# A change to a kernel

A Trainium2 kernel in Tile. Each change is traced through the code before it is run; then its result is given, and at the end why.

## The inputs

From the reference program:

~~~python
D_MODEL = 2048
BATCH = 1
SEQ = 256
DEPTH = 1
SSM_WIDTH = D_MODEL // 2
SSM_GROUP = 16
SSM_GROUPS = SSM_WIDTH // SSM_GROUP
SSM_STATE = 64
DT_MIN = 0.001
DT_MAX = 0.1
ATTN_HEADS = 8
HEAD_DIM = 128
ATTN_WIDTH = ATTN_HEADS * HEAD_DIM
MOBA_BLOCK = 256
MOBA_TOPK = 3
Q_BLOCK = 128
REL_BUCKETS = 32
REL_MAX_DIST = 128
D_FF = 4 * D_MODEL
N_MOD = 6
EPS = 1e-6
NEG_INF = -1e30
IN_WIDTH = SSM_WIDTH + 3 * ATTN_WIDTH + 2 * D_MODEL
kernel_name = "hybrid_s5_moba_gated_block"
_drawn_inputs = setup_inputs
def setup_inputs(seed: int = 0) -> dict:
    key = jax.random.key(seed)
    ks = jax.random.split(key, 24)
    f32 = jnp.float32
    nrm = lambda k, shape, s: jax.random.normal(k, shape, f32) * s
    n_idx = jnp.arange(SSM_STATE, dtype=f32)
    a_re = -0.5 + nrm(ks[4], (DEPTH, SSM_GROUPS, SSM_STATE), 0.01)
    a_im = math.pi * n_idx + nrm(ks[5], (DEPTH, SSM_GROUPS, SSM_STATE), 0.01)
    log_dt = jax.random.uniform(ks[6], (DEPTH, SSM_GROUPS), f32,
                                math.log(DT_MIN), math.log(DT_MAX))
    return {
        "x": nrm(ks[0], (BATCH, SEQ, D_MODEL), 1.0),
        "c": nrm(ks[1], (BATCH, D_MODEL), 1.0),
        "rel_bias": nrm(ks[2], (REL_BUCKETS, ATTN_HEADS), 0.5),
        "w_ada": nrm(ks[3], (DEPTH, D_MODEL, N_MOD * D_MODEL), 0.5 * D_MODEL ** -0.5),
        "b_ada": nrm(ks[7], (DEPTH, N_MOD * D_MODEL), 0.02),
        "norm_mix_g": 1.0 + nrm(ks[8], (DEPTH, D_MODEL), 0.02),
        "w_in": nrm(ks[9], (DEPTH, D_MODEL, IN_WIDTH), D_MODEL ** -0.5),
        "ssm_a_re": a_re,
        "ssm_a_im": a_im,
        "ssm_log_dt": log_dt,
        "ssm_b_re": nrm(ks[10], (DEPTH, SSM_GROUPS, SSM_STATE, SSM_GROUP), (2 * SSM_GROUP) ** -0.5),
        "ssm_b_im": nrm(ks[11], (DEPTH, SSM_GROUPS, SSM_STATE, SSM_GROUP), (2 * SSM_GROUP) ** -0.5),
        "ssm_c_re": nrm(ks[12], (DEPTH, SSM_GROUPS, SSM_GROUP, SSM_STATE), (2 * SSM_STATE) ** -0.5),
        "ssm_c_im": nrm(ks[13], (DEPTH, SSM_GROUPS, SSM_GROUP, SSM_STATE), (2 * SSM_STATE) ** -0.5),
        "ssm_d": nrm(ks[14], (DEPTH, SSM_WIDTH), 1.0),
        "w_glu": nrm(ks[15], (DEPTH, SSM_WIDTH, SSM_WIDTH), SSM_WIDTH ** -0.5),
        "b_glu": nrm(ks[16], (DEPTH, SSM_WIDTH), 0.02),
        "w_proj_ssm": nrm(ks[17], (DEPTH, SSM_WIDTH, D_MODEL), SSM_WIDTH ** -0.5),
        "w_proj_attn": nrm(ks[18], (DEPTH, ATTN_WIDTH, D_MODEL), ATTN_WIDTH ** -0.5),
        "w_out": nrm(ks[19], (DEPTH, D_MODEL, D_MODEL), D_MODEL ** -0.5),
        "norm_mlp_g": 1.0 + nrm(ks[20], (DEPTH, D_MODEL), 0.02),
        "w_ff1": nrm(ks[21], (DEPTH, D_MODEL, D_FF), D_MODEL ** -0.5),
        "w_ff2": nrm(ks[22], (DEPTH, D_FF, D_MODEL), D_FF ** -0.5),
        "norm_final_g": 1.0 + nrm(ks[23], (D_MODEL,), 0.02),
    }
def setup_inputs(seed=0):
    import zlib
    import numpy as np
    out = dict(_drawn_inputs(seed))
    spreads = {}
    factors = {'rel_bias': 3.412,
     'norm_mix_g': 8.0,
     'ssm_a_re': 64.0,
     'ssm_a_im': 64.0,
     'ssm_log_dt': 64.0,
     'ssm_b_re': 64.0,
     'ssm_b_im': 64.0,
     'ssm_c_re': 64.0,
     'ssm_c_im': 64.0,
     'w_glu': 2.732,
     'b_glu': 64.0,
     'norm_mlp_g': 6.184,
     'norm_final_g': 8.323}
    for name, (base, spread) in spreads.items():
        noise = np.random.default_rng([zlib.crc32(name.encode()), seed]).standard_normal(out[name].shape)
        drawn = base * np.exp(spread * noise) if base else spread * noise
        out[name] = __import__('jax').numpy.asarray(drawn.astype(out[name].dtype))
    for name, factor in factors.items():
        out[name] = (out[name] * factor).astype(out[name].dtype)
    return out
~~~

## The kernel

This version passes the check below. Parts that the changes do not touch are left out, as marked.

~~~python
import math
from contextlib import ExitStack, nullcontext
import numpy as np
import concourse.bacc as bacc
import concourse.bass as bass
import concourse.tile as tile
from concourse import mybir
from concourse.bass_utils import run_bass_kernel_spmd as _run
from concourse.masks import make_identity
F32 = mybir.dt.float32
F32R = mybir.dt.float32r
I32 = mybir.dt.int32
# ... lines 13 to 15 left out
P = 128
S = 256
D = 2048
KT = D // P
# ... lines 20 to 29 left out
PI2 = float(np.float32(np.round((2 * math.pi - PI1) * 2.0 ** 20) / 2.0 ** 20))
PI3 = 2 * math.pi - PI1 - PI2
SIN2PI = 2.0 * math.pi * (1.0 - 2.0 ** -21)
GELU_A = math.sqrt(0.044715)
GELU_B = math.sqrt(2.0 / math.pi)
VL = 383
# ... lines 36 to 49 stand in the diff
RS2 = .8
SEGS = ((2, 0, 2), (3, 0, 4), (4, 0, 4), (0, 2, 6), (1, 2, 6), (2, 2, 8), (3, 4, 8), (4, 4, 10), (0, 6, 10),
        (1, 6, 12), (2, 8, 12), (3, 8, 14), (4, 10, 16), (3, 14, 16), (0, 10, 16), (1, 12, 16), (2, 12, 16))
XP = ((0, 4), (4, 8), (8, 12), (12, 14), (14, 16))
RAT = 1.5
RSS = .43
# ... lines 56 to 59 left out
NB = 10
# ... lines 61 to 69 left out
class Kern:
    def __init__(self, ctx, tc, a, out):
        self.tc, self.nc, self.a, self.out = tc, tc.nc, a, out
        e = ctx.enter_context
        self.cp = e(tc.tile_pool(name="cp", bufs=1))
        self.big = e(tc.tile_pool(name="big", bufs=1))
        self.wp = e(tc.tile_pool(name="wp", bufs=3))
        self.ps = e(tc.tile_pool(name="ps", bufs=1, space=bass.MemoryType.PSUM))
        self.dr = e(tc.tile_pool(name="dr", bufs=1, space=bass.MemoryType.DRAM))
        self.lanes = {}
        self.early = True
        self.sown = self.seed = None
        self.pool8 = None
        self.last = self.gate = self.hgate = self.agate = None
        self.gates = []
        self.done = []
    def hot(self):
        return self.tc.high_priority(offset=HOT)
    def bank(self, name):
        return self.ps.tile([P, 512], F32, name=name, tag="mm", bufs=5)
    def four(self, name):
        if self.pool8 is None:
            return [self.bank(f"{name}{b}") for b in range(4)]
        self.pool8 = not self.pool8
        n = 1 if self.pool8 else 4
        return [(self.bank if b >= 4 - n else self.aux)(f"{name}{b}") for b in range(4)]
    def aux(self, name):
        return self.ps.tile([P, 512], F32, name=name, tag="ax", bufs=3)
    def tmp(self, name):
        return self.bank(name) if self.early else self.aux(name)
    def slot(self, tag, shape, dt=F32, name=None):
        return self.big.tile(shape, dt, name=name or tag, tag=tag, bufs=1)
    def a2(self, name):
        self.ahl = self.slot("AHL", [P, KT, 2, S], F32R, name=name)
        self.ah, self.al = self.ahl[:, :, 0, :], self.ahl[:, :, 1, :]
    def after(self, ins=None):
        return self.tc.issue_after(ins.ins) if ins else nullcontext()
    def pin(self, ins):
        return self.tc.keep_in_program_order(ins)
# ... lines 109 to 115 stand in the diff
                ln[0].pop(0)()
    def flush(self, *names):
        for n in names or list(self.lanes):
            while self.lanes[n][0]:
                self.lanes[n][0].pop(0)()
    def load(self, src, kt, c0):
        w = self.wp.tile([P, 1024], F32, name="wraw", tag="wraw", bufs=7)
        with self.after(self.last if self.early else None):
            self.last = self.nc.sync.dma_start(w, src[kt * P:(kt + 1) * P, c0:c0 + 1024])
        return w
    def split(self, hi, lo, src):
        with self.after(self.hgate):
            h = self.nc.scalar.copy(hi, src)
        with self.after(self.gate):
            s = self.nc.vector.tensor_sub(lo, src, hi.bitcast(F32))
# ... lines 131 to 137 stand in the diff
                if homes and n in homes:
                    hi, lo = homes[n]()
                else:
                    hi = self.wp.tile([P, 1024], F32R, name="whi", tag="whi", bufs=4)
                    lo = self.wp.tile([P, 1024], F32R, name="wlo", tag="wlo", bufs=4)
                self.gate, self.hgate = self.gates.pop(0) if self.gates else (None, None)
                self.split(hi, lo, w)
                self.gate = self.hgate = None
            yield kt, hi, lo
            self.step()
    def seeded(self, name, seeds):
        if self.sown:
            banks, self.sown = self.sown, None
            return banks
        banks = self.four(name)
        for bank, (old, view) in zip(banks, seeds or ()):
            with self.hot():
                self.seed = self.nc.scalar.copy(view(bank), old)
        return banks
    def tile_t(self, banks, hi, lo, xh, xl, first, last, turn=None, blks=range(8)):
        nc = self.nc
        for blk in blks:
            o = banks[blk // 2][:, (blk % 2) * S:(blk % 2 + 1) * S]
            c = slice(blk * P, (blk + 1) * P)
            with self.after(turn):
                nc.tensor.matmul(o, hi[:, c], xh, start=first and blk % 2 == 0, stop=False, skip_group_check=True)
            nc.tensor.matmul(o, hi[:, c], xl, start=False, stop=False, skip_group_check=True)
            self.mm = nc.tensor.matmul(o, lo[:, c], xh, start=False, stop=last, skip_group_check=True)
    def gemm_t(self, src, kts, c0, xh, xl, koff=0, mid=None, seeds=None, pre=None):
        banks = self.seeded("pt", seeds)
        n = len(kts)
        for i, (kt, hi, lo) in enumerate(self.stream(src, kts, c0)):
            turn = pre(kt) if pre else None
            if mid and i == n // 2:
                mid()
            self.tile_t(banks, hi, lo, xh[:, kt - koff, :], xl[:, kt - koff, :], not seeds and i == 0, i == n - 1, turn)
        return banks
    def gemm_2(self, src, kts, c0s, xh, xl, pre):
        banks = [[self.bank(f"pt{b}") for b in range(4)], [self.aux(f"pu{b}") for b in range(3)]]
        for i, (kt, hi, lo) in enumerate(self.stream(src, kts, c0s)):
            x, y, last = xh[:, kt, :], xl[:, kt, :], i >= 2 * len(kts) - 2
            self.tile_t(banks[i % 2], hi, lo, x, y, i < 2, last, blks=range(6 if i == 1 else 8))
            if i == 0:
                mm = self.mm
            if i == 1:
                pre((mm, self.mm))
                banks[1].append(self.bank("pu3"))
                self.tile_t(banks[1], hi, lo, x, y, True, last, blks=range(6, 8), turn=self.mm)
        return banks
    def stream2(self, src, kts, c0):
        for k0 in kts[::2]:
            with self.tc.high_priority(offset=OFF):
                w = self.wp.tile([P, 1024], F32, name="wraw", tag="wraw", bufs=7)
                self.last = self.nc.sync.dma_start(
                    w.rearrange("p (k n) -> p k n", k=2),
                    src[k0 * P:(k0 + 2) * P, c0:c0 + 512].rearrange("(k p) n -> p k n", p=P))
                hi = self.wp.tile([P, 1024], F32R, name="whi", tag="whi", bufs=4)
                lo = self.wp.tile([P, 1024], F32R, name="wlo", tag="wlo", bufs=4)
                self.gate, self.hgate = self.gates.pop(0) if self.gates else (None, None)
                self.split(hi, lo, w)
                self.gate = self.hgate = None
            yield k0, hi, lo
            self.step()
    def gemm_w(self, src, kts, c0, x2):
        nc = self.nc
        banks = self.four("pw")
        n = len(kts) // 2
        for i, (k0, hi, lo) in enumerate(self.stream2(src, kts, c0)):
            for b in range(4):
                c = [slice(k * 512 + b * P, k * 512 + (b + 1) * P) for k in range(2)]
                for k in range(2):
                    nc.tensor.matmul(banks[b], hi[:, c[k]], x2[:, k0 + k].rearrange("p h s -> p (h s)"),
                                     start=i + k == 0, stop=False, skip_group_check=True)
                for k in range(2):
                    self.mm = nc.tensor.matmul(banks[b][:, 0:S], lo[:, c[k]], x2[:, k0 + k, 0, :], start=False,
                                               stop=i == n - 1 and k == 1, skip_group_check=True)
        return banks
    def homes(self, at, tags):
# ... lines 216 to 226 left out
    def gemm_h(self, src, kts, c0, xh, xl, homes, tail, side=3, turns=((), ())):
        nc = self.nc
        banks = [self.bank(f"pn{b}") for b in range(4)]
        n = len(kts)
        def dot(t, s, i, kt, hi, lo):
            at = [z for j, z in turns[t] if i >= j][-1:]
            o, tk, c = banks[t * 2 + s], slice(t * P, (t + 1) * P), slice(s * 512, (s + 1) * 512)
            with self.after(self.turned[at[0]] if at else last):
                nc.tensor.matmul(o, xh[:, kt, tk], hi[:, c], start=i == 0, stop=False)
            nc.tensor.matmul(o, xl[:, kt, tk], hi[:, c], start=False, stop=False)
            self.mm = nc.tensor.matmul(o, xh[:, kt, tk], lo[:, c], start=False, stop=i == n - 1)
        held, last = [], None
        for i, unit in enumerate(self.stream(src, kts, c0, homes)):
            if i == n - tail - 2:
                self.lanes["ada"][1] = 0.0
            for t in range(2):
                if t and i >= n - tail:
                    held.append((i,) + unit)
                    continue
# ... lines 246 to 256 left out
    def gemm_e(self, src, kts, c0, xh, xl, homes, koff):
        nc = self.nc
        n = len(kts)
        def dot(o, t, c, i, kt, hi, lo, last=None):
            tk, kx = slice(t * P, (t + 1) * P), kt - koff
            with self.after(last):
                nc.tensor.matmul(o, xh[:, kx, tk], hi[:, c], start=i == 0, stop=False)
            nc.tensor.matmul(o, xl[:, kx, tk], hi[:, c], start=False, stop=False)
            self.mm = nc.tensor.matmul(o, xh[:, kx, tk], lo[:, c], start=False, stop=i == n - 1)
        first = [(self.bank("pe0"), slice(0, 512)), (self.aux("pe1"), slice(512, 1024))]
        held = []
        for i, unit in enumerate(self.stream(src, kts, c0, homes)):
            held.append((i,) + unit)
            for o, c in first:
                dot(o, 0, c, *held[-1])
        last = self.mm
        yield first
        then = []
        for name, c in (("pe2", slice(0, 512)), ("pe3", slice(512, 768)), ("pe4", slice(768, 1024))):
            o = (self.aux(name) if name == "pe3" else self.bank(name))[:, 0:c.stop - c.start]
            for u in held:
                dot(o, 1, c, *u, last=last)
            then.append((o, c))
        yield then
    def gemm_n(self, src, kts, c0, xh, xl, koff=0, tail=1, seeds=None, pre=None):
        nc = self.nc
        banks = self.seeded("pn", seeds)
        n = len(kts)
        held, prev = [], None
        for i, unit in enumerate(self.stream(src, kts, c0)):
            u = (i,) + unit
            held.append(u)
            turn = pre(unit[0]) if pre else None
            for t in range(2):
                if t and n - tail <= i < n - 1:
                    continue
                tk = slice(t * P, (t + 1) * P)
                for s in range(2):
                    o = banks[t * 2 + s]
                    c = slice(s * 512, (s + 1) * 512)
                    for q, kt, hi, lo in held if t else [u]:
                        kx = kt - koff
                        with self.after(prev if tail > 1 and i == n - 1 and t + s else turn):
                            nc.tensor.matmul(o, xh[:, kx, tk], hi[:, c], start=q == 0 and not seeds, stop=False,
                                             skip_group_check=bool(seeds))
                            nc.tensor.matmul(o, xl[:, kx, tk], hi[:, c], start=False, stop=False,
                                             skip_group_check=bool(seeds))
                            self.mm = last = nc.tensor.matmul(o, xh[:, kx, tk], lo[:, c], start=False, stop=q == n - 1,
# ... lines 305 to 309 left out
    def wide(self, *tags):
        out = []
        for tag in tags:
            n = {"VT": 4, "QT": 4}.get(tag, 2)
            t = self.slot(tag, [P, n, 1024], name="w" + tag)
            out += [t[:, i] for i in range(n)]
        return out
# ... lines 317 to 323 stand in the diff
                with self.after(self.last):
                    self.last = nc.sync.dma_start(w, self.a["wa0"][kt, j, i])
                ws.append(w.rearrange("p (k n) -> p k n", k=8))
        for j in (1, 0):
            p = bank[:, P * j:P * (j + 1)]
            with self.after(turns[1 - j]):
# ... lines 330 to 336 left out
            with self.after(self.root):
                self.scopy = nc.scalar.copy(acc, p)
            pc = bank[:, 256 + j:257 + j]
            self.adac = nc.tensor.matmul(pc, acc, self.ones[:, 0:1], start=True, stop=True, skip_group_check=True)
            with self.after(behind):
                dones[j](pc)
    def ada_two(self, dones):
        nc = self.nc
        st = {}
        own = self.wide("VT", "QT")
        def load(j, i):
            w = st[j, i] = own.pop(0)
            with self.after(self.last):
                self.last = nc.sync.dma_start(w, self.a["wa1"][j, i])
        def total(j, i):
            w = st.pop((j, i)).rearrange("p (k n) -> p k n", k=4)
            if i == 0 and j == 1:
                st["p"] = self.bank("adap")
            p = st["p"][:, 0:256]
            with self.after(self.mm):
# ... lines 357 to 360 left out
            if i == 3:
                acc = self.s4[:, 768 + 256 * j:1024 + 256 * j]
                with self.hot():
                    nc.scalar.copy(acc, p)
# ... lines 365 to 371 left out
    def ada_job(self, vec, k0, n, done):
        nc, v = self.nc, self.nc.vector
        pc = self.cp.tile([P, 2 * n], F32, name="pc", tag=f"pc{n}", bufs=3)
        st = {}
        def load(i):
            w = st[i] = self.wp.tile([P, 1024], F32, name="wraw", tag="wraw", bufs=7)
            r0 = vec * D + (k0 + i // 2) * P
            with self.after(self.last):
                ld = nc.sync.dma_start(w, self.a["wat"][r0:r0 + P, (i % 2) * 1024:(i % 2 + 1) * 1024])
            if self.early:
                self.last = ld
        def total(i):
            w = st.pop(i)
            with self.after(self.agate or (None if self.early else self.done[-1][0])):
                v.scalar_tensor_tensor(w, w, 1.0, self.cb[:, (i % 2) * 1024:(i % 2 + 1) * 1024], op0=OP.mult,
                                       op1=OP.mult, accum_out=pc[:, i:i + 1])
            if i == 2 * n - 1:
                s = self.cp.tile([P, n], F32, name="pcs", tag=f"pcs{n}", bufs=2)
                v.tensor_add(s, pc[:, 0::2], pc[:, 1::2])
                done(s)
# ... lines 392 to 399 left out
    def cb_part(self, i, gate=None):
        p = self.aux("adab")
        for k in range(4):
            self.nc.tensor.transpose(p[:, k * P:(k + 1) * P], self.rc[:, 4 * i + k:4 * i + k + 1].to_broadcast([P, P]),
                                     self.ident)
        with self.after(gate):
            self.nc.scalar.copy(self.cb[:, 512 * i:512 * i + 512], p)
    def ada_bcast(self, cols, dst, gate=None):
        p = self.aux("adab")
        for i in range(4):
            with self.after(gate):
                self.nc.tensor.transpose(p[:, i * P:(i + 1) * P], cols[:, i:i + 1].to_broadcast([P, P]), self.ident)
        self.nc.scalar.copy(dst, p)
    def col(self, name, n):
        return self.cp.tile([P, n], F32, name=name, tag=name)
    def consts(self):
# ... lines 416 to 427 left out
        self.id2 = self.col("id2", 64)
        v.tensor_add(self.id2, self.ident[:, 0:64], self.ident[:, 64:128])
# ... lines 430 to 432 left out
    def rows(self):
        nc, a = self.nc, self.a
        self.cols = self.col("cols", 136)
        nc.gpsimd.dma_start(self.cols, a["cols"])
        self.gmix = self.cols[:, 0:16]
        self.gmlp = self.cols[:, 16:32]
        self.bglu = self.cols[:, 32:40]
        self.bada = [self.cols[:, 40 + 16 * i:56 + 16 * i] for i in range(6)]
    def load_x(self):
        self.x = self.slot("X16", [P, 2, D], name="x")
        def piece(t, c):
            with self.after(None if self.early else self.last):
                self.nc.sync.dma_start(self.x[:, t, c], self.a["x"][0, t * P:(t + 1) * P, c])
        return [lambda t=t, c=c: piece(t, slice(c, c + 1024)) for c in (0, 1024) for t in range(2)]
    def rstd(self, ss, n, name, base=None):
# ... lines 448 to 451 left out
        nc.vector.tensor_scalar(v, ss, 1.0 / D, EPS if base is None else base, op0=OP.mult, op1=OP.add)
# ... lines 453 to 458 left out
    def rest(self, parts, name):
        b = self.col(name, 1)
        self.nc.vector.reduce_sum(b, parts, axis=AX.X)
        self.nc.vector.tensor_scalar(b, b, 1.0 / D, EPS, op0=OP.mult, op1=OP.add)
        return b
    def norm1(self):
        nc, v = self.nc, self.nc.vector
        x = self.x
        p = self.bank("ss")[:, 0:S]
        jk = self.slot("S1", [P, KT, S], name="junk")
        for i, (k0, k1) in enumerate(XP):
            sq = nc.scalar.activation(jk[:, k0:k1], x[:, k0:k1], AF.Square)
            m = (k1 - k0) // 2
            v.tensor_add(jk[:, k0:k0 + m], jk[:, k0:k0 + m], jk[:, k0 + m:k1])
            for k in range(k0, k0 + m):
                with self.after(self.bv if i == 3 else None):
                    nc.tensor.matmul(p, self.ones, jk[:, k], start=k == 0, stop=k1 == KT and k == k0 + m - 1)
# ... lines 476 to 481 left out
        nc.scalar.copy(sb, p)
        q = self.bank("sst")
# ... lines 484 to 486 left out
        q = self.bank("rb")
        for t in range(2):
            nc.tensor.transpose(q[:, t * P:(t + 1) * P], r[:, t:t + 1].to_broadcast([P, P]), self.ident)
# ... lines 490 to 492 left out
    def scale_x(self, kts):
        x = self.x[:, kts[0]:kts[-1] + 1, :]
        self.nc.vector.tensor_mul(x, x, self.R[:, None, :].to_broadcast([P, len(kts), S]))
    def make_h0(self, kt, A, B):
        nc, v = self.nc, self.nc.vector
        h = self.big.tile([P, 2, S], F32, name="htmp", tag="htmp", bufs=1)
        a, b, x = A[:, kt:kt + 1], B[:, kt:kt + 1], self.x[:, kt, :]
        hh = nc.scalar.activation(self.ah[:, kt, :], x, AF.Identity, scale=a, bias=b)
        v.tensor_scalar(h[:, 0], x, a, b, op0=OP.mult, op1=OP.add)
        self.h0 = (v.tensor_sub(self.al[:, kt, :], h[:, 0], self.ah[:, kt, :].bitcast(F32)), hh)
        self.done.append(self.h0)
    def make_h1(self, kts, A, B):
        nc, v = self.nc, self.nc.vector
        for ks in self.pairs(kts):
            o = slice(ks[0], ks[-1] + 1)
            h = self.big.tile([P, 2, S], F32, name="htmp", tag="htmp", bufs=1)
            with self.after(self.done[-1][0]):
                self.scale_x(ks)
            for k, kt in enumerate(ks):
                nc.scalar.activation(h[:, k, :], self.x[:, kt, :], AF.Identity, scale=A[:, kt:kt + 1],
                                     bias=B[:, kt:kt + 1])
            self.split(self.ah[:, o, :], self.al[:, o, :], h)
    def bias_prep(self):
# ... lines 516 to 521 left out
        nc.gpsimd.tensor_copy(rw.rearrange("b (r h) -> b r h", h=H), rb[:, None, :].to_broadcast([32, P // H, H]))
        p = self.bank("bv")
# ... lines 524 to 528 left out
    def bias_load(self):
        self.tz = self.slot("S5", [P, H, S], name="tz")
        s = self.scr
        for g in range(8):
            src = bass.AP(tensor=s.tensor, offset=s.offset + 127 - 16 * g, ap=[[H * VL - 1, 16], [VL, H], [1, S]])
            self.nc.gpsimd.dma_start(self.tz[16 * g:16 * g + 16], src)
# ... lines 535 to 561 left out
        are, aim, ldt = par[:, 0:32], par[:, 32:64], par[:, 64:96]
# ... lines 563 to 587 left out
    def ssm_sines(self):
# ... lines 589 to 592 left out
        with self.after(self.done[-1][1]):
# ... lines 594 to 602 left out
        pre = tmp(7)
        v.tensor_add(pre, tmp(4), sh)
# ... lines 605 to 612 left out
    def ssm_ratio(self):
# ... lines 614 to 616 left out
        are, aim = par[:, 0:32], par[:, 32:64]
        pre, pim, t, den = tmp(7), self.Aim[:, 0], tmp(9), tmp(8)
# ... lines 619 to 623 left out
        v.tensor_mul(fr, pre, are)
# ... lines 625 to 628 left out
        v.tensor_mul(t, pre, aim)
        v.tensor_sub(fi, fi, t)
        v.tensor_mul(fi, fi, den)
        self.fr, self.fi = fr, fi
    def ssm_load(self):
        self.spar = self.s4[:, 0:96]
        self.nc.gpsimd.dma_start(self.spar, self.a["spar"][:, 0:96])
        self.d2 = self.col("d2", 32)
# ... lines 637 to 645 stand in the diff
        self.cc = self.slot("QT", [P, 2, 32, 4, 16], name="cc")
        for i in range(2):
            self.nc.scalar.activation(self.cc[:, i, :, 0, :], self.ct[:, i], AF.Copy, scale=1.0 - 2.0 * i)
    def cmul(self, orr, oi, ar, ai, xr, xi, neg=False):
        v = self.nc.vector
        n = int(np.prod(xr.shape[2:]))
        sh = list(xr.shape)
        t1, t2 = [self.tt[:, i, 0:32 * n] for i in range(2)]
        if len(sh) == 3:
            t1, t2 = [z.rearrange("p (j q) -> p j q", q=16) for z in (t1, t2)]
            bc = lambda s: s[:, :, None].to_broadcast(sh)
        else:
            t1, t2 = [z.rearrange("p (j k q) -> p j k q", k=sh[2], q=16) for z in (t1, t2)]
            bc = lambda s: s[:, :, None, None].to_broadcast(sh)
# ... lines 660 to 663 left out
    def parts(self, build, part):
        ops = []
        def job(i):
            if i == 0:
                ops.extend(build(part))
            with self.after(self.done[-1][0]):
                for op in ops[2 * i:2 * i + 2]:
                    op()
        return [lambda i=i: job(i) for i in range(3)]
    def ssm_build1(self, part):
# ... lines 674 to 686 left out
    def ssm_build2(self, i, b):
        nc = self.nc
        self.VT = self.bp.rearrange("p i j s c -> p i j (s c)")
        p = self.aux("trv")
        for k in range(8):
            for h in range(2):
                q = slice(64 * h, 64 * h + 64)
                nc.tensor.matmul(p[q, k * 64:(k + 1) * 64], self.VT[q, i, 8 * b + k, :], self.ident[q, q],
                                 start=True, stop=True)
        nc.scalar.copy(self.VT[:, i, 8 * b:8 * b + 8, :], p.rearrange("q (k n) -> q k n", n=64))
    def ssm_build3(self, part):
        c = self.cc
        A1, A2 = [(self.Are[:, k], self.Aim[:, k]) for k in range(2)]
        if part == 0:
            return self.cmul(c[:, 0, :, 1], c[:, 1, :, 1], *A1, c[:, 0, :, 0], c[:, 1, :, 0], neg=True)
        else:
# ... lines 703 to 712 stand in the diff
                nc.scalar.copy(nr[:, i], self.cmp[:, 2 + i, 8 * b:8 * b + 8, None, :].to_broadcast([P, 8, 4, 16]))
        def block(b):
            nr = self.tt[:, b % 2].rearrange("p (i j s c) -> p i j s c", i=2, s=4, c=16)
            js = slice(8 * b, 8 * b + 8)
            p = self.aux("rk")
            for k in range(8):
                for i in range(2):
                    for h in range(2):
                        q = slice(64 * h, 64 * h + 64)
                        nc.tensor.matmul(p[q, k * 64:(k + 1) * 64], nr[q, i, k].rearrange("p s c -> p (s c)"),
                                         self.cc[q, i, 8 * b + k].rearrange("p s c -> p (s c)"),
                                         start=i == 0, stop=i == 1)
            pv = p.rearrange("q (k n) -> q k n", n=64)
# ... lines 726 to 744 stand in the diff
        for ks in self.pairs(kts):
            p = self.tmp("trh")
            for k, kt in enumerate(ks):
                for t in range(2):
                    self.nc.tensor.transpose(p[:, k * S + t * P:k * S + (t + 1) * P],
                                             x[:, t, kt * P:(kt + 1) * P], self.ident)
            yield p
    def put_h(self, x, kts):
        self.xr = self.slot("RT", [P, 8, S], name="xr")
        for ks, p in zip(self.pairs(kts), self.make_h_t(x, kts)):
            self.nc.scalar.copy(self.xr[:, ks[0] - kts[0]:ks[-1] + 1 - kts[0], :], p.rearrange("p (k s) -> p k s", s=S))
    def make_h(self, kts, A, B):
        nc = self.nc
        for ks in self.pairs(kts):
            h = self.big.tile([P, 2, S], F32, name="htmp", tag="htmp", bufs=1)
            for k, kt in enumerate(ks):
                nc.scalar.activation(h[:, k, :], self.xr[:, kt - kts[0], :], AF.Identity,
                                     scale=A[:, kt:kt + 1], bias=B[:, kt:kt + 1])
            o = slice(ks[0], ks[-1] + 1)
            self.split(self.ah[:, o, :], self.al[:, o, :], h)
    def attn1(self, h):
# ... lines 766 to 772 left out
        st = self.cp.tile([P, 6], F32, name="ast", tag="ast", bufs=2)
        for i, c, z in ((0, slice(0, 128), self.tz[:, h, 128:256]), (1, slice(128, 384), self.tz[:, h, :])):
            v.tensor_tensor_reduce(s[:, c], p[:, c], z, -scale, 3e38, OP.add, OP.min, accum_out=st[:, i:i + 1])
        for i, c in enumerate((slice(0, 128), slice(128, 384))):
# ... lines 777 to 781 left out
    def attn2(self, h):
# ... lines 783 to 787 left out
        nc.scalar.copy(pT, p2[:, 0:384])
    def attn3(self, h):
# ... lines 790 to 796 left out
        nc.scalar.copy(self.yatt[:, h, :], p3[:, 0:S])
    def attn_jobs(self):
# ... lines 799 to 804 left out
        for h in range(H):
            jobs.append(job((self.attn2, h)))
            jobs.append(job((self.attn3, h), (self.attn1, h + 2)) if h + 2 < H else job((self.attn3, h)))
        return jobs
    def hop(self, out, q):
        for j4 in range(4):
            for s in range(4):
                for h in range(2):
                    u = self.U2[64 * h + 16 * s:64 * h + 16 * s + 16, j4, :]
                    y = (self.yT if out else self.uT)[32 * j4 + 16 * h:32 * j4 + 16 * h + 16, s]
# ... lines 815 to 819 left out
    def hop_out(self):
        self.yT = self.slot("S3", [P, 4, 8, 64], name="yT")
        self.hop(True, self.nc.gpsimd)
    def ssm_start(self):
        self.rw = self.slot("SV", [P, 4, 512], name="rw")
        self.sri = self.slot("S5", [P, 2, 2, 512], name="sri")
        self.nc.vector.memset(self.sri.rearrange("p e i (j c) -> p (e i j) c", c=64)[:, :, 0:1], 0.0)
        self.nc.vector.memset(self.rw[:, 3].rearrange("p (k c) -> p k c", c=64)[:, :, 0:1], 0.0)
    def ssm_table(self, b):
        nc, v = self.nc, self.nc.vector
        if b == 0:
            self.tbl = self.slot("S3", [P, 2, 2, 512], name="tbl")
        cs, sn = self.tbl[:, b % 2, 0], self.tbl[:, b % 2, 1]
        v.tensor_mul(sn.rearrange("p (k c) -> p k c", c=64), self.cvec[:, None, :].to_broadcast([P, 8, 64]),
                     self.g[:, b::4, None].to_broadcast([P, 8, 64]))
# ... lines 835 to 857 left out
    def ssm_in(self, b):
# ... lines 859 to 868 left out
        nc.scalar.copy(dk.rearrange("p (k c) -> p k c", c=64)[:, :, 1:64],
                       self.mag4[:, b::4, None].to_broadcast([P, 8, 63]))
# ... lines 871 to 876 left out
    def ssm_scan(self, b):
# ... lines 878 to 884 left out
        lo = lambda z: f(z)[:, :, 0:63]
        hi = lambda z: f(z)[:, :, 1:64]
        v.tensor_mul(hi(sr), lo(wr), lo(cs))
        v.tensor_mul(lo(t1), lo(wi), lo(sn))
        v.tensor_sub(hi(sr), hi(sr), lo(t1))
        v.tensor_mul(hi(si), lo(wr), lo(sn))
        v.tensor_mul(lo(t1), lo(wi), lo(cs))
        v.tensor_add(hi(si), hi(si), lo(t1))
    def ssm_ys(self, b):
        nc = self.nc
        p = self.aux("ys")
        for k in range(8):
            c = slice(k * 64, (k + 1) * 64)
            j = 4 * k + b
            for i in range(3):
                for h in range(2):
# ... lines 901 to 904 left out
                    else:
                        nc.tensor.matmul(p[q, c], self.RT[q, j, :], self.U2[q, b, c], start=False, stop=True)
        nc.scalar.copy(self.U2[:, b, :], p)
    def ssm_gelu(self):
        nc, v = self.nc, self.nc.vector
        for h in range(4):
            y = self.U2[:, h, :]
            t = self.big.tile([P, 512], F32, name="gt", tag="htmp", bufs=1)
            with self.after(self.done[-1][1]):
# ... lines 914 to 918 left out
    def body(self):
        nc, a, v = self.nc, self.a, self.nc.vector
        with self.hot():
# ... lines 922 to 930 left out
            x = self.x = self.slot("X16", [P, KT, S], name="xt")
            for k0, k1 in XP:
                nc.sync.dma_start(x[:, k0:k1, :], a["xt"][:, k0:k1, :])
            self.ident = self.col("ident", P)
            make_identity(nc, self.ident)
            self.cz = self.tz0[:, 1536:2048].rearrange("p (k m) -> p k m", k=KT)
# ... lines 937 to 942 left out
        A1, B1 = self.col("A1", KT), self.col("B1", KT)
        A2, B2 = self.col("A2", KT), self.col("B2", KT)
# ... lines 945 to 959 left out
        win = a["w_in"][0]
        with self.tc.high_priority(offset=OF1):
# ... lines 962 to 965 left out
            self.a2("ah")
            one0 = lambda kt: {1: fin_scale(1, A1, lambda: self.gmix, kt, 1), 0: fin_shift(0, B1, kt, 1)}
            self.ada_one(0, self.aux("adap"), one0(0), (self.sst, self.sst), self.x0)
            self.make_h0(0, A1, B1)
            with self.after(self.h0[0]):
                v.tensor_copy(self.R, self.rb[:, 0:S])
        self.gates = [(self.h0[0], self.scopy), (self.h0[0], self.h0[1])]
        def one(turns):
# ... lines 974 to 979 stand in the diff
        two, two_load, two_total = self.ada_two((fin_scale(1, A1, lambda: self.gmix, 2, 2), fin_shift(0, B1, 2, 2)))
        def second(i):
            with self.tc.high_priority(offset=OF1):
# ... lines 983 to 1002 stand in the diff
            if part and "p" not in gpart:
                gpart["p"] = self.slot("S4", [P, 8, S], name="gp")
            if not part:
                self.ga = self.slot("X16", [P, KT, S], name="ga")
            t = gpart["p"] if part else self.ga
            return [(t[:, 2 * b:2 * b + 2, :], pair) for b in range(4)]
        gpart = {}
# ... lines 1010 to 1016 stand in the diff
            v.tensor_add(s, acc, self.bada[vec][:, 4 * ch:4 * ch + 4])
            return s
        def fin_g1(ch):
            def f(acc):
                g1t[ch] = gcol(2, ch, acc)
            return f
        def g1_row(ch):
            while ch not in g1t:
                self.lanes["ada"][0].pop(0)()
# ... lines 1026 to 1028 left out
        late = self.ahead(mod2(0) + mod2(1) + sum([self.ada_job(2, 4 * ch, 4, fin_g1(ch)) for ch in range(4)], [])
                          + mod2(2) + mod2(3))
        ready = {0, 1}
        def need(kt):
            while kt not in ready:
                self.lanes["ada"][0].pop(0)()
        cols = (1024, 2048, 3072, 0, 4096)
        begun = set()
        homes = (lambda: qk_home(0), lambda: qk_home(1), v_home, u_home, lambda: g_home(True))
        def qkvu(which, k0, k1, pre=None, after=None):
            old = homes[which]() if which in begun else None
            gemm = self.gemm_n if which == 2 else self.gemm_t
            pre = pre or need
            def hook(kt):
                turn = pre(kt)
                if kt == k0 + 1 and after in begun and self.pool8 is not None:
                    self.sown = self.seeded("pn" if after == 2 else "pt", homes[after]())
# ... lines 1046 to 1055 stand in the diff
                fin(acc)
                self.make_h1(range(k0, k0 + 2), A1, B1)
                ready.update((k0, k0 + 1))
                if k0 == 4:
                    self.lanes["ada"][1] = R1
                if k0 == KT - 2:
                    self.lanes["ada"][1] = R3
                    self.lanes["ssm"][1] = SR2
            return f
        chain = sum([self.ada_job(1, k0, 2, fin_scale(1, A1, lambda: self.gmix, k0, 2))
# ... lines 1066 to 1073 stand in the diff
            i = turn["n"] = turn.get("n", -1) + 1
# ... lines 1075 to 1095 stand in the diff
                                                       lambda: self.ssm_trigs((0, 1))], 0.7)
            if n == NB:
                self.pool8 = None
        self.flush("ssm", "tab")
        ga = self.ga
        self.asc = ga[:, 8:14, :].rearrange("p k s -> p (k s)").rearrange("p (i n) -> p i n", i=2)
        self.yatt = self.slot("T", [P, 8, S], name="yatt")
        gb = self.slot("S1", [P, KT, S], name="gb")
# ... lines 1104 to 1109 left out
        for b in range(4):
            bgl += [lambda b=b: self.ssm_in(b), lambda b=b: scan(b)]
            if b:
                bgl.append(lambda b=b: self.ssm_ys(b - 1))
            if b < 2:
                bgl.append(lambda b=b: table(b + 2))
        bgl.append(lambda: self.ssm_ys(3))
        bgl.append(self.ssm_gelu)
        bgl.append(self.hop_out)
        self.lane("m", self.attn_jobs() + [self.ssm_start], RAT, -2.0)
        self.lanes["ada"][1] = RS0
        def to_ssm():
            self.flush("m")
            self.lane("m", bgl, RSS)
            self.lanes["ada"][1] = RS1
        for i in range(1, 4):
            if i == 3:
                self.lanes["ada"][1] = RS2
            dst, c0 = ((ga, 4096), (ga, 5120), (gb, 6144), (gb, 7168))[i]
            banks = self.gemm_t(win, range(KT), c0, self.ah, self.al, mid=to_ssm if i == 1 else None)
            for b in range(4):
                nc.scalar.copy(dst[:, (i % 2) * 8 + 2 * b:(i % 2) * 8 + 2 * b + 2, :],
                               banks[b].rearrange("p (k s) -> p k s", s=S))
        self.flush("m")
        self.lanes["ada"][1] = RPA
        def sig(t, q):
            d = t[:, 4 * q:4 * q + 4, :].rearrange("p k s -> p (k s)")
            with self.after(self.done[-1][1]):
                nc.scalar.activation(d, d, AF.Sigmoid)
        self.lane("sig", [lambda t=t, q=q: sig(t, q) for t in (gb, ga) for q in range(4)], 1.0)
        yh = self.slot("SV", [P, 8, S], F32R, name="yh")
        yl = self.slot("S5", [P, 8, S], F32R, name="yl")
# ... lines 1142 to 1152 left out
        self.gate, self.hgate = self.done[-4]
# ... lines 1154 to 1156 left out
        banks = self.gemm_t(a["w_glu"][0], range(8), 0, yy[:, 0], yy[:, 1])
# ... lines 1158 to 1169 left out
        mh, ml = self.ah, self.al
# ... lines 1171 to 1179 left out
        self.lane("x", self.load_x(), .25, -.5)
        self.lane("g1", [lambda ch=ch: g1_row(ch) for ch in range(4)], .25)
        self.lanes["ada"][1] = RWO
# ... lines 1183 to 1185 left out
        for cg in range(2):
            if cg:
                self.pin(nc.scalar.activation(self.col("dum1", 1), self.eps, AF.Sqrt))
            if cg:
                parts = self.gemm_h(a["w_out"][0], range(KT), cg * 1024, mh, ml, self.homes(
                    KT - TW, ("VT", "QT", "T", "SV", "S3", "RT", "S5")), TW,
                                    turns=((), ((KT - 3, 1),)))
                banks = next(parts)
            else:
                banks = self.gemm_n(a["w_out"][0], range(KT), cg * 1024, mh, ml)
# ... lines 1196 to 1213 left out
        def norm2(t, turn):
            add1(t)
            turn()
            with self.hot():
# ... lines 1218 to 1223 left out
                for c in range(2):
                    trh.append(self.tmp("trh"))
# ... lines 1226 to 1229 left out
            def piece(c):
                tk = slice(t * P, (t + 1) * P)
                with self.hot():
                    h = self.big.tile([P, 4, P], F32, name="htmp", tag="htmp", bufs=1)
# ... lines 1234 to 1238 left out
                return self.done[-1]
# ... lines 1240 to 1242 left out
        next(parts)
        h01 = []
        piece1 = norm2(1, lambda: h01.append(piece0(1)))
# ... lines 1246 to 1248 left out
        self.gates = [(None, None)] + [(scaled[0], None)] * 2 + [(scaled[0], roots[0])] * 2 + [(h01[0], h00[1])]
        self.gates += [(scaled[1], self.square), (scaled[1], roots[1])]
        g2b = self.slot("S3", [P, D], name="g2b")
        def fin_g2(ch):
            return lambda acc: self.ada_bcast(gcol(5, ch, acc), g2b[:, ch * 512:(ch + 1) * 512])
        late2 = self.ahead(sum([self.ada_job(5, 4 * ch, 4, fin_g2(ch)) for ch in range(4)], []))
# ... lines 1255 to 1337 left out
        parts = []
# ... lines 1339 to 1394 left out
def _layouts(i):
    f = lambda n: np.asarray(i[n])[0]
    cols = [f("norm_mix_g").reshape(16, P), f("norm_mlp_g").reshape(16, P), f("b_glu").reshape(8, P),
# ... lines 1398 to 1427 left out
~~~

## The check

Each version is built for the chip and then run in the instruction-level simulator with its race detector on. The run must end, and the outputs must be finite and agree with the reference within bounds. A version can fail by a data race, a semaphore race, a deadlock, NaN or inf, wrong values, a read of memory that it has not written, or a refusal by the build. The simulator fills memory that was never written with NaN and refuses most reads of bytes that still belong to an earlier tile. Tile gives a tile its slot at its first write; tiles of one tag take their slots in the order in which the code first writes them, while other ready work may be reordered; a deadlock over slots is found when the kernel is built. The race detector takes semaphore waits and drains, with what follows from them, as order. Queue order serves between TensorE's matmuls and transposes, except in the row-tile case below; on another engine it does not order a compute instruction's write after an earlier compute instruction's read, whatever the distance. It also counts as data races, when nothing orders them, two engines on one PSUM bank and 32-partition quadrant, reads included; two matmuls from different row tiles of one tiling mode into one bank and quadrant; and two Pool instructions in which different Q7 cores both read or both write the same 16 partitions, the cores being counted from each operand's start partition. A wait on an engine's compute instruction covers its earlier compute instructions. Most reads of SBUF or PSUM bytes last written under another tensor's name are refused, padding included.

## Change 1, to the kernel above

~~~diff
--- before.py
+++ after.py
@@ -36,14 +36,14 @@
 OFF = 300
 HOT = 4000
 OF1 = 3000
-SR1 = .36
+SR1 = .22
 SR2 = 1.4
 SC = 0.0
 NS = 2
 SL = 3
 R0 = 1.25
 R1 = .92
-R3 = .1
+R3 = .05
 R4 = .9
 RS0 = 1.0
 RS1 = .25
@@ -109,7 +109,7 @@
     def lane(self, name, jobs, rate, credit=0.0):
         self.lanes[name] = [list(jobs), rate, credit]
     def step(self):
-        for ln in self.lanes.values():
+        for ln in list(self.lanes.values()):
             ln[2] = min(ln[2] + ln[1], 3.0)
             while ln[0] and ln[2] >= 1.0:
                 ln[2] -= 1.0
@@ -131,7 +131,10 @@
         self.done.append((s, h))
         return s
     def stream(self, src, kts, c0, homes=None):
-        tiles = [(kt, c0) for kt in kts] if isinstance(c0, int) else [(kt, c) for kt in kts for c in c0]
+        if kts is None:
+            tiles = c0
+        else:
+            tiles = [(kt, c0) for kt in kts] if isinstance(c0, int) else [(kt, c) for kt in kts for c in c0]
         for n, (kt, c) in enumerate(tiles):
             with self.tc.high_priority(offset=OFF):
                 w = self.load(src, kt, c)
@@ -317,7 +320,7 @@
     def ada_one(self, kt, bank, dones, turns, behind=None):
         nc = self.nc
         ws = []
-        own = self.wide("S5", "RT") if kt else None
+        own = self.wide("S5", "S3") if kt else None
         for j in (1, 0):
             for i in range(2):
                 w = own.pop(0) if own else self.wp.tile([P, 1024], F32, name="wraw", tag="wraw", bufs=7)
@@ -637,9 +640,12 @@
         self.nc.gpsimd.dma_start(self.d2, self.a["spar"][:, 96:128])
     def ssm_load_bc(self):
         self.cmp = self.slot("S5", [P, 4, 32, 16], name="cmp")
-        self.ct = self.slot("RT", [P, 2, 32, 16], name="ct")
         with self.after(self.last):
             self.nc.sync.dma_start(self.cmp[:, 0:2], self.a["bt"])
+        self.lane("ct", [self.ssm_load_c, lambda: None, self.ssm_cc], 1.0)
+    def ssm_load_c(self):
+        self.ct = self.wp.tile([P, 1024], F32, name="wraw", tag="wraw", bufs=7).rearrange(
+            "p (i j c) -> p i j c", i=2, c=16)
         with self.after(self.last):
             self.nc.sync.dma_start(self.ct, self.a["ct"])
     def ssm_cc(self):
@@ -703,10 +709,6 @@
             return self.cmul(c[:, 0, :, 2:4], c[:, 1, :, 2:4], *A2, c[:, 0, :, 0:2], c[:, 1, :, 0:2], neg=True)
     def ssm_build4(self):
         nc, v = self.nc, self.nc.vector
-        def diag():
-            self.RT = self.slot("RT", [P, 32, 64], name="rt")
-            v.tensor_mul(self.RT, self.id2[:, None, :].to_broadcast([P, 32, 64]),
-                         self.d2[:, :, None].to_broadcast([P, 32, 64]))
         def spread(b):
             nr = self.tt[:, b % 2].rearrange("p (i j s c) -> p i j s c", i=2, s=4, c=16)
             for i in range(2):
@@ -726,19 +728,21 @@
             for s in range(4):
                 o = self.RT[:, js, 16 * s:64]
                 v.scalar_tensor_tensor(o, pv[:, :, 0:64 - 16 * s], self.rmask[:, s:s + 1], o, op0=OP.mult, op1=OP.add)
-        def first():
-            diag()
-            spread(0)
         def rest(b):
             if b < 3:
                 spread(b + 1)
             block(b)
-        return [first] + [lambda b=b: rest(b) for b in range(4)]
+        return [lambda: spread(0)] + [lambda b=b: rest(b) for b in range(4)]
+    def ssm_diag(self):
+        self.RT = self.slot("RT", [P, 32, 64], name="rt")
+        self.nc.vector.tensor_mul(self.RT, self.id2[:, None, :].to_broadcast([P, 32, 64]),
+                                  self.d2[:, :, None].to_broadcast([P, 32, 64]))
     def ssm_builds(self):
-        return ([self.ssm_load_bc] + [lambda: None] * 2 + [self.ssm_cc]
-                + sum([self.parts(self.ssm_build1, i) for i in range(4)], [])
-                + sum([self.parts(self.ssm_build3, i) for i in (0, 1)], [])
-                + [lambda i=i, b=b: self.ssm_build2(i, b) for i in range(2) for b in range(4)] + self.ssm_build4())
+        return ([self.ssm_load_bc, lambda: None]
+                + sum([self.parts(self.ssm_build1, i) for i in (0, 1)], [])
+                + sum([self.parts(self.ssm_build3, i) for i in (0, 1)], []) + self.ssm_build4() + [self.bias_load]
+                + sum([self.parts(self.ssm_build1, i) for i in (2, 3)], [])
+                + [lambda i=i, b=b: self.ssm_build2(i, b) for i in range(2) for b in range(4)])
     def pairs(self, kts):
         return [kts[i:i + 2] for i in range(0, len(kts), 2)]
     def make_h_t(self, x, kts):
@@ -974,6 +978,8 @@
             with self.tc.high_priority(offset=OF1):
                 with self.after(self.h0[0]):
                     self.scale_x(range(1, 2))
+                with self.after(self.done[-1][0]):
+                    self.ssm_diag()
                 self.ada_one(1, self.bank("adap"), one0(1), turns)
                 self.make_h0(1, A1, B1)
             self.gates = [(self.h0[0], self.scopy), (self.h0[0], self.h0[1])]
@@ -983,20 +989,22 @@
                 turn = None
                 for z in two[4 * i:4 * i + 4]:
                     two_load(*z)
-                for z in two[4 * i - 4:4 * i] if i else ():
+                for z in two[4 * i - 8:4 * i - 4] if i > 1 else ():
                     turn = two_total(*z)
-                if i == 2:
+                if i == 3:
                     self.make_h1(range(2, 4), A1, B1)
             return turn
         self.qk = self.slot("S1", [P, 2, 8, S], name="qk")
         self.v = self.slot("SV", [P, 2, 1024], name="v")
-        self.uT = self.slot("S3", [P, 4, 8, 64], name="uT")
+        self.uT = None
         pair = lambda p: p.rearrange("p (k s) -> p k s", s=S)
         def qk_home(i):
             return [(self.qk[:, i, 2 * b:2 * b + 2, :], pair) for b in range(4)]
         def v_home():
             return [(self.v[:, b // 2, (b % 2) * 512:(b % 2 + 1) * 512], lambda p: p) for b in range(4)]
         def u_home():
+            if self.uT is None:
+                self.uT = self.slot("S3", [P, 4, 8, 64], name="uT")
             return [(self.uT[:, :, 2 * b:2 * b + 2, :], lambda p: p.rearrange("p (k c s) -> p s k c", k=2, s=4))
                     for b in range(4)]
         def g_home(part):
@@ -1010,7 +1018,8 @@
         def evac(homes, banks):
             for (d, view), bank in zip(homes, banks):
                 with self.hot():
-                    nc.scalar.copy(d, view(bank))
+                    c = nc.scalar.copy(d, view(bank))
+            return c
         g1t = {}
         def gcol(vec, ch, acc):
             s = self.cp.tile([P, 4], F32, name="gc", tag=f"gc{ch}", bufs=1)
@@ -1046,10 +1055,25 @@
                     self.gates = [(None, None), (None, self.seed)]
                 return turn
             banks = gemm(win, range(k0, k1), cols[which], self.ah, self.al, seeds=old, pre=hook)
-            self.gates = []
             with self.after(self.seed if self.sown else None):
-                evac(g_home(False) if which == 4 and k1 == KT else homes[which](), banks)
+                c = evac(g_home(False) if which == 4 and k1 == KT else homes[which](), banks)
             begun.add(which)
+            return c
+        def units_ug(pre):
+            order = [(3, 0), (3, 1), (4, 0), (4, 1), (3, 2), (3, 3), (4, 2), (4, 3)]
+            banks = {}
+            for i, (kt, hi, lo) in enumerate(self.stream(win, None, [(kt, cols[w]) for w, kt in order])):
+                w = order[i][0]
+                turn = pre(kt)
+                if w not in banks:
+                    banks[w] = self.four("pt")
+                self.tile_t(banks[w], hi, lo, self.ah[:, kt, :], self.al[:, kt, :], kt == 0, kt == 3, turn)
+                if i == 5:
+                    evac(u_home(), banks[3])
+                    self.sown = self.seeded("pt", homes[0]())
+                    self.gates = [(None, None)] * 2 + [(None, self.seed)]
+            evac(g_home(True), banks[4])
+            begun.update((3, 4))
         def fin_h(k0):
             fin = fin_shift(0, B1, k0, 2)
             def f(acc):
@@ -1066,8 +1090,9 @@
                      + self.ada_job(0, k0, 2, fin_h(k0)) for k0 in range(4, KT, 2)], [])
         self.lane("ada", [], 0.0)
         pairs = self.gemm_2(win, range(2), cols[0:2], self.ah, self.al, one)
+        self.gates = [(None, None)] * 2
         for w in range(2):
-            evac(qk_home(w), pairs[w])
+            self.gates.append((None, evac(qk_home(w), pairs[w])))
             begun.add(w)
         turn = {}
         def early(kt):
@@ -1075,21 +1100,27 @@
             if i in (0, 1, 2):
                 return second(i)
             if i == 3:
+                turn["t"] = second(i)
                 self.early = False
                 ready.update((2, 3))
                 self.lane("ada", self.ahead(chain) + late, R0, 1.0)
+                return turn["t"]
         def par(f):
             with self.after(self.done[-1][0]):
                 f()
         self.lane("par", [lambda: par(self.ssm_angles), lambda: par(self.ssm_exps)] + [lambda: None] * 4
                   + [lambda: par(self.ssm_sines), lambda: par(self.ssm_ratio)], 1.0)
-        def ready_bias():
-            self.bias_load()
+        def built():
             self.lanes["ada"][1] = R4
-        self.lane("ssm", [lambda: None] * SL + self.ssm_builds() + [ready_bias], SR1, SC)
+        self.lane("ssm", [lambda: None] * SL + self.ssm_builds() + [built], SR1, SC)
         self.pool8 = True
         for n, u in enumerate(SEGS):
-            qkvu(*u, pre=early if n < 2 else None, after=SEGS[n + 1][0] if n < NB else None)
+            if n == 0:
+                self.gates += [(None, None), (None, qkvu(*u, pre=early))]
+                units_ug(early)
+            if n < 3:
+                continue
+            qkvu(*u, after=SEGS[n + 1][0] if n < NB else None)
             if n == 13:
                 self.hop_in()
                 self.lane("tab", [lambda: None] * 4 + [lambda: self.ssm_table(0), lambda: self.ssm_table(1),
~~~

### Trace

1. Hunks in order.
- `SR1` and `R3` change lane rates.
- `step` iterates over a list copy.
- `stream` accepts ready-made (kt, column) pairs.
- `ada_one` for kt 1 borrows tags S5 and S3 instead of S5 and RT.
- `ct` moves from tag RT to a `wraw` tile, loaded and consumed by a new lane "ct".
- The diagonal becomes `ssm_diag`, called inside `one`.
- `ssm_builds` is reordered, and `bias_load` now precedes build1 parts 2 and 3.
- `second` delays its totals by one call.
- `uT` is created lazily.
- `evac` and `qkvu` return a copy, and `qkvu` no longer clears `self.gates`.
- `units_ug` replaces segments 1 and 2, interleaving weight columns 3072 and 4096 for kt 0 to 3.

2. `for ln in list(self.lanes.values())`: `ssm_load_bc` runs inside a step and inserts a lane. The copy prevents a dictionary-size error. The new lane is first visited one step later, with credit 0+1.0, and gives `ssm_load_c`, the no-op and `ssm_cc` on three successive steps. At rate .22, `ssm_load_bc` is job 4 and needs 4/.22, so step 19. The load is then step 20 and `ssm_cc` is step 22.

3. Is `cc` written before build3 reads it? After `ssm_load_bc` come one no-op and six build1 parts, so build3's first job is number 12. Job 12 is far from step 22 at .22. Even at 1.4 per step, eight jobs take five or more steps, and the "ct" lane needs three. `cc` precedes its reader.

4. `ct` shape: [P,1024] as i=2, c=16 gives j=32, matching `self.ct[:, i]`. It holds one of 7 `wraw` slots from the DMA until the two activations. Those need QT, whose earlier tiles were the ada_two weights, all totalled by the fourth `early` call. Nothing they await comes later in the code than a following `wraw` tile. No slot cycle appears here.

5. RT: `self.slot("RT", [P, 32, 64])` is 8 KiB and now lives from `one` to `ssm_ys`. The printed users between were `ada_one` and `ct`, and both moved away. `put_h` also names RT; no printed line calls it. Operands: `id2` comes from `consts`. `d2` comes from `ssm_load`, whose call is left out, but every line from 1029 to the `gemm_2` call is printed without it, so it was made earlier. The broadcast multiply is a legal VectorE operation in SBUF. Tile orders the later `scalar_tensor_tensor` on RT behind it.

6. S3: the wide tile is [P,2,1024], 8 KiB, the same as uT (4·8·64·4 bytes). uT is first written by `evac(u_home(), ...)`, after ada_one's reads. The `is None` guard keeps one uT for all later segments. Earlier S3 owners, if any, are in left-out lines.

7. S5: `bias_load` writes tz once cmp is released. The last printed cmp read is `spread(3)`, before it. Could build1 parts 2 and 3 still read cmp? Their body is left out. Such a read would be one of cmp's accessors, so the release would wait for it, while tz's gpsimd DMA would simply go later. None of the printed code between feeds on tz. `spread` needs `cmp[:, 2 + i]`, presumably from part 0 or 1; the deciding lines are unseen.

8. `second`: two has 8 entries, one per borrowed VT/QT quarter. Call 0 loads 0:4. Call 1 loads 4:8 with no totals. Call 2 loads nothing and totals 0:4. Call 3 totals 4:8, then makes h for 2 and 3. Calls 0 and 1 are in the v segment, and calls 2 and 3 are at units i=0 and i=1. The first unit with kt=2 is i=4, after `make_h1`. All eight tiles are held at once, exactly the `own` list's length. This holds.

9. `units_ug` indices: order entries are (w, kt) and the stream receives (kt, cols[w]). Both gemms start at kt 0 and stop at kt 3. u finishes at i=5, where `evac(u_home(), banks[3])` stands, and g finishes at i=7.

10. PSUM. v takes four mm banks (pool8 goes to False). At i=0 `pre` opens adap, the fifth mm. u takes three ax and one mm (True), the mm being a v slot once evacuated. At i=2 g takes four mm (False). With u's one, that makes five, so adap must be free, and its totals ended at i=1. At i=5 u is copied out, and the seed takes three ax and one mm (True), namely u's former slots. That is five mm and three ax live, exactly the limit, with no circular wait.

11. Written-bits for the seeded q banks: q's matmuls have start False, so the bits must be set over all 512 columns. adap writes only part of its bank and would be a bad slot for a seed. While g holds four slots and u's bank the fifth, the adap slot must be among g's. The seed can only get u's slot. u wrote blocks 2b and 2b+1, with start only on the even block, so all 512 columns are set. The ax banks are u's as well. The next seed, for k, takes g's fully written banks.

12. `rk` and `trv` use ax with start on every 64-column block, leaving bits mostly clear. Can an ax seed follow them? By parity the last ax seed serves n=9 and is sown in n=8, near step 35. The first `rk` is job 19. At .22 it is nowhere near; SR2 comes with the last chain group, forty-odd ada entries after the first at .92, near step 50. So `rk` comes near step 58, while n=10 and later seed only mm. The reordering stays clear of the seeds.

13. g's home S4 against the `par` lane: if its temporaries lie in `s4`, they end with `ssm_ratio` at step 8. g's evac is after step 10, as before.

14. Gates. After `gemm_2` the list is two empty pairs, then the q and k copies. v pops the two empty ones. `self.gates += [...]` keeps the same list object, because with `after=None` the hook does not rebind it. Units then pop q, k, none, v. Each gate is an instruction earlier in the code. After i=5, `[(None, None)] * 2 + [(None, self.seed)]` reaches the first split of n=3. That seed waits only on u's matmuls, whose splits are past. Dropping `self.gates = []` leaves only such backward edges.

15. The ssm lane now ends near step 72, while `ssm_table` jobs start near step 70. Their scratch is left out. The printed part shows S3 only, released by `hop_in`. The end-of-loop flush finishes "ssm" first.

16. Forecast: no printed line gives a fault. The riskiest new access is the ScalarE seeding of q's banks inside `units_ug`, closed by `evac(u_home(), banks[3])` and the full-bank writes before it. The remaining doubt is slot ownership in unseen lines, where a deadlock found at build would come first.

Verdict before the run: it passes the check (chance of passing: 77 in 100).

### Result

The version passed the check.

## Why change 1 passed

A near version deadlocked:

~~~text
DeadlockException: Deadlock detected!
Tile rw_3955 (needed by I-3958, InstMemset from kernel.py::831) is waiting for a slot of tag 'SV' of pool 'big' (bufs=1); all of that tag's slots are held by v_245.
Tile pt0_833 (needed by I-837, InstTensorCopy from kernel.py::158) is waiting for a slot of tag 'ax' of pool 'ps' (bufs=3); all of that tag's slots are held by pt0_571, pt1_572, pt2_573.
Tile pt3_664 (needed by I-683, InstMatmult from kernel.py::166) is waiting for a slot of tag 'mm' of pool 'ps' (bufs=5); all of that tag's slots are held by adap_639, pt0_661, pt1_662, pt2_663, pt3_574.
[cut]
~~~

From that version to this one:

~~~diff
--- before.py
+++ after.py
@@ -988,9 +988,9 @@
             with self.tc.high_priority(offset=OF1):
                 turn = None
-                for z in two[4 * i - 8:4 * i - 4] if i < 4 else ():
+                for z in two[4 * i:4 * i + 4]:
                     two_load(*z)
-                for z in two[4 * i - 16:4 * i - 12] if i > 3 else ():
+                for z in two[4 * i - 8:4 * i - 4] if i > 1 else ():
                     turn = two_total(*z)
-                if i == 5:
+                if i == 3:
                     self.make_h1(range(2, 4), A1, B1)
             return turn
@@ -1098,7 +1098,7 @@
         def early(kt):
             i = turn["n"] = turn.get("n", -1) + 1
-            if i in (2, 3, 4):
+            if i in (0, 1, 2):
                 return second(i)
-            if i == 5:
+            if i == 3:
                 turn["t"] = second(i)
                 self.early = False
~~~

The easiest place to break is the life of `adap` in the `mm` tag, which has five slots. `ada_two` opens it when the totals start, and it serves both vectors until the second four totals are done. Calls 0 and 1 of `early` fall in the v segment, and calls 2, 3, ... at units 0, 1, ... of `units_ug`. Here `two[4 * i - 8:4 * i - 4] if i > 1` puts the totals in calls 2 and 3, so at units 0 and 1. Unit 2 then asks for g's four banks with only u's single `mm` bank beside them: five.

The near version used `two[4 * i - 16:4 * i - 12] if i > 3`, so the totals fell in calls 4 and 5, at units 2 and 3. Unit 2 opened `adap` and then g's four, beside u's `pt3_574`: six. The message shows it: `pt3_664` waits while `adap_639`, `pt0_661`, `pt1_662`, `pt2_663` and `pt3_574` hold the tag. The last totals of `adap` stand behind `with self.after(self.mm)`, hence behind g's unit-2 matmuls, likely the closing link of the cycle; u's bank cannot free before unit 5. The waits of `pt0_833` and `rw_3955` likely follow from it.

The rule comes from the code's slot counts and the message.

On a chip. No chip run of this version is shown, and a pass in the simulator leaves that open.

The trace in hindsight. The forecast was right. Step 10 decided it, with step 8: `adap` opens at i=0, "its totals ended at i=1", and g opens at i=2. The recount agrees: g's four plus u's one make five.

Step 1 is false in "weight columns 3072 and 4096": `cols` is `(1024, 2048, 3072, 0, 4096)`, so entry 3 gives u column 0, and 3072 is v's. The slot count does not depend on it.

Step 14 is false in "That seed waits only on u's matmuls": its banks free only after the copies of `evac(u_home(), banks[3])`, and it reads q's home. Those are also earlier in the code, so the edge still points backward.

Step 16 ranks the seeding of q's banks as riskiest; the near run shows the nearest fault was `adap`.

Steps 5, 6, 7, 13 and 15 lean on left-out lines, and step 12 on the unprinted `ahead`. The pass settles those doubts for this build and simulator run.

To carry over. When a change interleaves two accumulation groups and moves a helper's PSUM bank by a few calls, map each call number to its loop unit and count the tag's live banks at every opening, including those held for a later matmul queued behind the new group's own.
